# A change to a kernel

A Trainium2 kernel in raw Bass. Each change is traced through the code before it is run; then its result is given, and at the end why.

## The inputs

From the reference program:

~~~python
D_MODEL = 1024
BATCH = 1
SEQ = 512
DEPTH = 1
D_MIX = D_MODEL
DN_WIDTH = D_MIX // 2
DN_HEAD_K = 128
DN_HEAD_V = 128
DN_HEADS = DN_WIDTH // DN_HEAD_V
CONV_WIDTH = 4
CHUNK = 64
DF_WIDTH = D_MIX - DN_WIDTH
DF_HEAD_QK = 64
DF_HEAD_V = 2 * DF_HEAD_QK
DF_HEADS = DF_WIDTH // DF_HEAD_V
Q_BLOCK = 128
EPS = 1e-6
DN_QK = DN_HEADS * DN_HEAD_K
DN_V = DN_HEADS * DN_HEAD_V
DF_QK = DF_HEADS * 2 * DF_HEAD_QK
DF_V = DF_HEADS * DF_HEAD_V
COL_SIZES = (DN_QK, DN_QK, DN_V, DN_V, DN_HEADS, DN_HEADS, DF_QK, DF_QK, DF_V, DF_V)
IN_COLS = sum(COL_SIZES)
COL_OFFSETS = tuple(int(o) for o in np.cumsum(COL_SIZES)[:-1])
N_META = 16
D_FF = 2816
RET_HEADS = 4
RET_DK = 256
RET_DV = 512
RET_CHUNK = 128
ATT_HEADS = 8
ATT_DH = 128
IDX_HEADS = 8
IDX_DH = 64
TOPK_MAX = 256
DSA_QBLOCK = 32
ROPE_THETA = 10000.0
RET_QK = RET_HEADS * RET_DK
RET_V = RET_HEADS * RET_DV
ATT_W = ATT_HEADS * ATT_DH
IDX_Q = IDX_HEADS * IDX_DH
D_IN = sum(IN_SPLITS)
_drawn_inputs = setup_inputs
def setup_inputs(seed=0):
    out = dict(first_inputs(seed))
    for name, value in second_inputs(seed + 1).items():
        if name != "x":
            out[name + "_2"] = value
    return out
def setup_inputs(seed=0):
    import zlib
    import numpy as np
    out = dict(_drawn_inputs(seed))
    spreads = {}
    factors = {'q_gain': 2.765,
     'k_gain': 3.041,
     'lambda_q1': 8.0,
     'lambda_k1': 8.0,
     'lambda_k2': 21.64,
     'df_out_gain': 2.93,
     'ffn1_norm_2': 5.893,
     'mix_norm_2': 4.23,
     'ffn2_norm_2': 7.811,
     'final_norm_2': 8.269,
     'lambda_q2': 3.98}
    for name, (base, spread) in spreads.items():
        noise = np.random.default_rng([zlib.crc32(name.encode()), seed]).standard_normal(out[name].shape)
        drawn = base * np.exp(spread * noise) if base else spread * noise
        out[name] = __import__('jax').numpy.asarray(drawn.astype(out[name].dtype))
    for name, factor in factors.items():
        out[name] = (out[name] * factor).astype(out[name].dtype)
    return out
~~~

## The kernel

This version passes the check below. Parts that the changes do not touch are left out, as marked.

~~~python
from contextlib import ExitStack
import numpy as np
import concourse.bass as bass
from concourse import mybir
F32 = mybir.dt.float32
F32R = mybir.dt.float32r
ALU = mybir.AluOpType
ACT = mybir.ActivationFunctionType
AX = mybir.AxisListType
P = 128
D = 1024
KD = D // P
# ... lines 13 to 29 left out
RET_H = 4
# ... lines 31 to 41 left out
SQUARES_BEFORE_LAST = 1 + 3 * KD + RET_H * 8
SQUARES_BEFORE = [1, 1 + KD, 1 + 2 * KD + RET_H * 8]
# ... lines 44 to 47 left out
def results():
    r = []
    add = lambda key, blocks=0: r.append((key, blocks))
# ... lines 51 to 137 left out
    for hd in range(RET_H):
# ... lines 139 to 148 left out
        if hd + 1 < RET_H:
# ... lines 150 to 153 left out
        if hd + 1 < RET_H:
            add(("rn", hd))
    add(("gr", 0), 1)
    add(("rn", RET_H - 1))
    for j in range(1, GR_EARLY):
        add(("gr", j), 1)
    for j in range(KD):
        add(("wr", RET_H - 1, j), j % 2)
    for j in range(GR_EARLY, KD):
        add(("gr", j), 1)
    for j in range(KD):
        add(("mx", j), 1)
    ffn_results(add, 2)
    add(("norm", 5))
    return r
def ffn_jobs():
    jobs = []
    for p in range(1, KF // 2):
        jobs.append(("gate", p))
        if p % ROUND == 0:
            jobs += [("down", p // ROUND - 1, d) for d in range(KD // 2)]
        jobs.append(("up", p))
    return jobs
ROUND = 4
ROUNDS = KF // 2 // ROUND
REST = KF - 2 * ROUND * ROUNDS
JOBS = ffn_jobs()
MIX = 3
MIX_JOBS = [("rq", hd) for hd in range(1, RET_H)] + [("rg", hd, p) for hd in range(RET_H) for p in range(2)]
# ... lines 183 to 188 stand in the diff
RAWS = ["A11", "A12", "A22"]
SUMS = ["S1", "S2", "S3", "S4"]
BANKS = ["pa", "pe", "pb", "pc"]
FFN_RS = {1: 1, 2: 1}
SEEDS = ["P1", "P5", "P6", "P7"]
TOKEN_SUMS = ["T2", "T1", "T4", "T3"]
F_PARTS = ["B11", "B2", "T"]
PARTS_OF_FFN = len(F_PARTS) * ROUND * ROUNDS + REST
def f_part(i, pair, part):
    at = (i - 1) * PARTS_OF_FFN
    if pair < ROUND * ROUNDS:
        return at + len(F_PARTS) * pair + F_PARTS.index(part) + 1
    return at + len(F_PARTS) * ROUND * ROUNDS + 2 * (pair - ROUND * ROUNDS) + part + 1
def f_sum(i, pair):
    return (i - 1) * ROUND * ROUNDS + pair + 1
def job_at(i, n):
    return JOB_START[i] + n
def kept_at(job):
    return 2 * MIX_JOBS.index(job)
def product_at(i, n, name):
    return len(PRODUCTS) * job_at(i, n) + PRODUCTS.index(name) + 1
def operand_at(i, n, name):
    return len(OPERANDS) * job_at(i, n) + OPERANDS.index(name) + 1
def raw_low_at(i, n, name):
    return len(RAWS) * job_at(i, n) + RAWS.index(name) + 1
def sum_at(i, n, name):
    return len(SUMS) * job_at(i, n) + SUMS.index(name) + 1
def seed_at(i, n, name):
    return len(SEEDS) * job_at(i, n) + SEEDS.index(name) + 1
# ... lines 218 to 312 left out
    pair, r = divmod(s, PAIR_STEPS)
    return pair, r % 2, r // 2
def att_head(s):
    pair, j, _ = att_step(s)
# ... lines 317 to 338 left out
def fill_places():
    units, complete = {}, {}
    for g in range(ATT_H // 2):
        todo = projection_units(g + 1)
        cost, places, before = sum(u[3] for u in todo), PAIR_STEPS, 0
        for u in todo:
# ... lines 345 to 347 left out
            if u[0][0] != "ao" and (u is todo[-1] or todo[todo.index(u) + 1][0] != u[0]):
# ... lines 349 to 355 left out
TURNED = {k: i + 1 for i, k in enumerate(ROTATED)}
# ... lines 357 to 359 left out
for _key, _ in RESULTS:
# ... lines 361 to 366 left out
    elif _key in [("ho", i) for i in LATE_HEADS]:
        _p = (6 + LATE_HEADS.index(_key[1]), 1)
# ... lines 369 to 376 left out
    elif _key[0] in BANKS:
        _p = (BANKS.index(_key[0]) + (2 * (_key[2] % 2) if _key[0] in ("pb", "pc") else 0), 1)
# ... lines 379 to 412 left out
    elif _key[0] == "rn" and _key[1] + 1 < RET_H:
# ... lines 414 to 453 left out
def operand_place(i, n, name):
    o = (len(OPERANDS) * n + OPERANDS.index(name)) % (2 * RING)
# ... lines 456 to 485 left out
def rotations():
    pos = np.arange(TT, dtype=np.float32)
    def table(d, copies, signed):
        inv = np.float32(ROPE_THETA) ** (-np.arange(0, d, 2, dtype=np.float32) / np.float32(d))
        angle = (pos[:, None] * inv[None, :].astype(np.float32)).astype(np.float32).T
        cos, sin = np.cos(angle), np.sin(angle)
        cos = np.concatenate([cos] * copies)
        sin = np.concatenate([sin * (-1 if signed and k % 2 == 0 else 1) for k in range(copies)])
        return [cos, sin]
    t = table(128, 2, True) + table(64, 4, True) + table(256, 1, False)
    return np.ascontiguousarray(np.stack(t).transpose(1, 0, 2).astype(np.float32))
def retention_decay():
    out = np.zeros((P, RET_H, TT), np.float64)
    k, q = np.arange(P)[:, None], np.arange(TT)[None, :]
    for hd in range(RET_H):
# ... lines 501 to 513 left out
        self.engine, self.sem, self.count, self.last = engine, sem, 0, None
    def own(self, ins):
        self.count += 1
        ins.then_inc(self.sem, 1)
        self.last = (self.sem, self.count)
    def sig(self, ins, sem, value):
        ins.then_inc(sem, 1)
        self.last = (sem, value)
    def sync(self):
        self.engine.wait_ge(*self.last)
def build(nc, w_dram, x_dram, meta_dram, const_dram, small_dram, rot_dram, dec_dram, out_dram):
    with ExitStack() as ctx:
        def sb(name, shape, dt=F32, scope=ctx):
            return scope.enter_context(nc.sbuf_tensor(name, shape, dt))
        def sem(name):
            return ctx.enter_context(nc.semaphore(name))
# ... lines 530 to 555 left out
        with ExitStack() as scope:
# ... lines 557 to 559 left out
            t2_raw = sb("mix_sums", [P, KD // 2, 4, T // 2], F32, scope)
# ... lines 561 to 604 left out
        with ExitStack() as mix:
# ... lines 606 to 643 left out
            rqk_hi = mb("rqk_hi", [P, 4, TT], F32R)
            rqk_lo = mb("rqk_lo", [P, 4, TT], F32R)
# ... lines 646 to 725 left out
        s_gate = sem("gate_used")
        s_sigm = sem("att_gate_made")
        s_dec = sem("decay_loaded")
        s_rst = sem("ret_score_decayed")
        s_rsthi = sem("ret_score_hi_made")
        s_rstlo = sem("ret_score_lo_made")
        s_rqkhi = sem("ret_rotated_hi_made")
        s_rqklo = sem("ret_rotated_lo_made")
        s_rvhi = sem("ret_values_hi_made")
        s_y = sem("y_made")
        s_gained = sem("final_gain_in")
        s_rotd = sem("ret_rotated")
        s_rtt = sem("ret_rotation_loaded")
        s_out = sem("out_stored")
        s_hout = sem("h_stored")
        s_hback = sem("h_loaded")
        s_yaout = sem("att_out_stored")
        s_yaback = sem("att_out_loaded")
        s_kept = [sem(f"job_outputs_stored{i}") for i in range(2)]
        s_rql = sem("ret_queries_loaded")
# ... lines 746 to 752 stand in the diff
        kept_dram = nc.dram_tensor("kept", (P, 2 * len(MIX_JOBS), T), F32, kind="Internal").ap()
        h_dram = nc.dram_tensor("h_kept", (P, KD, T), F32, kind="Internal").ap()
        ya_dram = nc.dram_tensor("ya_kept", (P, KD, T), F32, kind="Internal").ap()
        def ret_scores(buffer, kt):
            at = sum(RET_WIDTHS[:kt])
            return buffer[:, at:at + RET_WIDTHS[kt]]
        residual_squares = [square[0][:], rs[0][:]]
        rs0, squares0 = dsz[:, 0, :], [dqk[:, k, :] for k in range(KD)]
        def out_made(a, k):
            return OUT_MADE[a] + sum(k1 <= k for _, k1 in OUT_PARTS[a])
        def halves(ap):
            return ap.rearrange("p (a c) -> p a c", a=2)
        def weight_part(i, n, name):
            if name in SUMS:
                return slot(("wx" if name == "S3" else "wy", i))[:, 0:512]
            b = FFN_FIRST[i] + 2 * n + (name[1] == "2")
            return w_raw[b % RING][:, (name[2] == "2") * 512:(name[2] == "2") * 512 + 512]
        def wait_kept(eng, n):
            eng.wait_ge(s_kept[n % 2], 16 * (n // 2 + 1))
        def staged(n):
# ... lines 773 to 775 left out
        def wait_f(eng, i, p, j):
# ... lines 777 to 779 left out
            n = JOBS.index(("up", p))
# ... lines 781 to 807 left out
        dnv = lambda name, n: n * len(DNV) + DNV.index(name) + 2
        block = ctx.enter_context(nc.Block())
        @block.sync
        def _(sp):
# ... lines 812 to 837 left out
            for a, (c0, c1) in enumerate(LAST_COLS):
# ... lines 839 to 842 left out
        def _(act):
# ... lines 844 to 903 left out
            def operand_high(i, n, name):
                j, cols = operand_place(i, n, name)
                o = len(OPERANDS) * n + OPERANDS.index(name)
# ... lines 907 to 1240 left out
            def rotate(key, half, w, heads=None):
                i = rot[0]
                wait_result(act, key)
                if i >= 2:
                    act.wait_ge(s_turned, i - 1)
                else:
                    act.wait_ge(s_sqd, made["sq"] - KD)
                for p in heads or range(0, P, 2 * half):
                    for a, b in ((p, p + half), (p + half, p)):
                        if w == T:
                            ins = nc.scalar.activation(square[i % 2][a:a + half, 0:T], slot(key)[b:b + half, 0:T], ACT.Copy)
                        else:
                            ins = nc.scalar.activation(halves(square[i % 2][:])[a:a + half], ps_all(key)[b:b + half], ACT.Copy)
                        A.own(ins) if (p, a) != (P - 2 * half, P - half) else A.sig(ins, s_rot, i + 1)
                rot[0] += 1
            ahead(("ik",))
            rsqrt(("norm", 2), 1.0 / D, TT)
            rotate(("ik",), 32, T, (64,))
            for j in range(4):
                x_high(2, 2 * j, 0, x2_hi)
                ahead(("iq", j))
                rotate(("iq", j), 32, T)
# ... lines 1263 to 1268 left out
            def projected(key):
                name, g = key[0], key[1]
                if name in ("aq", "ak"):
                    rotate(key, 64, T if name == "aq" else TT)
# ... lines 1273 to 1338 left out
                ahead(("ao", j))
                if j:
                    att_out_away(j - 1)
            att_out_away(KD - 1)
            def sigmoid(j):
                if j - 2 >= GR_EARLY:
                    act.wait_ge(s_gate, j - 1)
                copy_out(("gr", j), gates_kept[:, j, :] if j < GR_EARLY else square[j % 2][:, 0:T], ACT.Sigmoid)
            def keys_out(hd, j):
                copy_out(("rk", hd, j), rk_raw[:, j, :], w=TT)
            def rotated_high(hd, a):
                act.wait_ge(s_rotd, 2 * hd + a + 1)
                w = (T, TT)[a]
                for c in range(2):
                    A.sig(nc.scalar.activation(rqk_hi[:, 2 * a + c, 0:w], xt[c][:, 0:w], ACT.Copy), s_rqkhi, 4 * hd + 2 * a + c + 1)
            def values_out(hd):
                for i in range(2):
                    wait_result(act, ("rv", hd, i))
                    A.sig(nc.scalar.activation(rv[:, 2 * i:2 * i + 2, :].rearrange("p a c -> p (a c)"),
# ... lines 1358 to 1380 stand in the diff
                values_out(0)
                operand_high(i, 0, "A22")
                turn(i, 1)
                for n in range(len(MIX_JOBS)):
# ... lines 1385 to 1390 stand in the diff
                    if nxt:
                        operand_high(i, n + 1, "S1")
                    if n:
                        wait_evac(act, ("pb", i, n - 1))
                    copy_on(spare[:, 0:half], "pe", i, n, "P5")
                    if nxt:
                        operand_high(i, n + 1, "S2")
                    for taken in FREE["pc", i, n]:
                        wait_evac(act, taken)
                    copy_on(slot(("pc", i, n))[:, 0:half], "pb", i, n, "P6")
                    if nxt:
                        operand_high(i, n + 1, "A12")
                        operand_high(i, n + 1, "S3")
                    if n:
                        wait_evac(act, ("pe", i, n - 1))
                    copy_on(spare[:, HALF:HALF + half], "pc", i, n, "P7")
                    if nxt:
                        operand_high(i, n + 1, "S4")
                        operand_high(i, n + 1, "A22")
                    if n + 2 < len(MIX_JOBS):
                        turn(i, n + 2)
                made["w"], made["stop"] = FFN_FIRST[i] + FFN_BLOCKS[i], FFN_FIRST[2]
                w_split(made["w"] + RING - 1)
            def gates_in(hd):
                for p, buffer in enumerate((rg_early, rg_late)):
                    at = kept_at(("rg", hd, p))
                    wait_kept(act, at // 2)
                    act.dma_start(buffer[:], kept_dram[:, at:at + 2, :]).then_inc(s_rgl[p], 16)
            def queries_in(hd):
                at = kept_at(("rq", hd))
                wait_kept(act, at // 2)
                for j in range(2):
                    act.dma_start(square[j][:, 0:T], kept_dram[:, at + j, :]).then_inc(s_rql, 16)
            act.dma_start(rt_rot[:], rot_dram[:, 4:6]).then_inc(s_rtt, 16)
# ... lines 1425 to 1430 stand in the diff
                    w_split(BLOCK["rv", hd, 2] + RING + 1)
                    values_out(hd)
                    w_split(BLOCK["rv", hd, 2] + RING + 3)
                for kt in range(NQ):
                    act.wait_ge(s_rst, 5 * hd + kt + 1)
                    A.sig(nc.scalar.activation(ret_scores(rst_hi, kt), xt[kt % 2][:, 0:RET_WIDTHS[kt]], ACT.Copy),
                          s_rsthi, NQ * hd + kt + 1)
                act.wait_ge(s_rst, 5 * hd + 5)
                act.wait_ge(s_last, hd + 1)
                A.sig(nc.scalar.activation(rvm_parts[32:32 + M, :], rvm[0:M, :], ACT.Copy), s_rvmhi, 2 * hd + 1)
# ... lines 1441 to 1454 stand in the diff
                    for n in range(len(MIX_JOBS) - 2, len(MIX_JOBS)):
# ... lines 1456 to 1461 stand in the diff
                    nc.scalar.activation(buffer[:], buffer[:], ACT.Silu).then_inc(s_rgs, 1)
                if hd + 1 == RET_H:
                    for k in range(0, KD, 2):
                        act.dma_start(h[:, k:k + 2, TQ], h_dram[:, k:k + 2, :]).then_inc(s_hback, 16)
# ... lines 1466 to 1471 stand in the diff
            act.dma_start(ya_early[:], ya_dram[:, 0:GATES_KEPT, :]).then_inc(s_yaback, 16)
            act.dma_start(ya_late[:, 0:KD - GATES_KEPT, :], ya_dram[:, GATES_KEPT:KD, :]).then_inc(s_yaback, 16)
            made["table"] = None
            for j in range(1, GR_EARLY):
                ahead(("gr", j))
                sigmoid(j)
            for j in range(KD):
                ahead(("wr", RET_H - 1, j))
            for j in range(GR_EARLY, KD):
                ahead(("gr", j))
                if j == GR_EARLY:
                    x_high(2, 0, M, merged_hi)
                sigmoid(j)
                x_high(1, j - 1, M, merged_hi)
            x_high(1, KD - 1, M, merged_hi)
            for j in range(KD):
                ahead(("mx", j))
                if j:
                    x_high(1, j - 1, M)
# ... lines 1491 to 1499 left out
            for a, (c0, c1) in enumerate(LAST_COLS):
# ... lines 1501 to 1512 left out
        def _(dve):
            V = Own(dve, s_v)
            made = {"rs": 0, "x": 0, "acc": 0}
            def split(makers, c0=0, k0=0, hi=x_hi, lo=x_lo, ks=None):
                d0 = c0 if hi is x_hi else 0
                ks = ks or range(k0, k0 + len(makers))
                def low(m, k):
                    dve.wait_ge(s_xhi, m + 1)
                    V.sig(nc.vector.tensor_tensor(lo[:, k, d0:], xt[m % 2][:, c0:TT],
                                                  hi[:, k, d0:].bitcast(F32), ALU.subtract), s_xlo, m + 1)
                for i, maker in enumerate(makers):
# ... lines 1524 to 1550 left out
            for k in range(KD):
# ... lines 1552 to 1554 left out
                nc.vector.scalar_tensor_tensor(mixed_lo[:, k, :], h[:, k, TQ], sml("norm_gain", k), mixed_hi[:, k, :].bitcast(F32),
                                               ALU.mult, ALU.subtract).then_inc(s_ulo, 1)
# ... lines 1557 to 1570 left out
            def normed_low(k):
                dve.wait_ge(s_xhi, k + 1)
                V.sig(nc.vector.tensor_tensor(x_lo[:, k, M:TT], xt[k % 2][:, M:TT], x_hi[:, k, M:TT].bitcast(F32), ALU.subtract),
# ... lines 1574 to 1590 left out
            for j in range(12):
                if j == 11:
                    b = BLOCK[("ab",)]
                    dve.wait_ge(s_lo, LO_PIECES * (whole(b) + 1))
                    for i, w in enumerate((w_hi, w_lo)):
# ... lines 1596 to 1727 left out
            for n in range(NQ):
                tok = slice(n * P, n * P + P)
                if n == 1:
                    V.sync()
                    wait_evac(dve, ("lam",))
                    V.own(nc.vector.scalar_tensor_tensor(lamt[:, 4:5], lamt[:, 2:3], LAMBDA_INIT, lamt[:, 3:4], ALU.add, ALU.subtract))
# ... lines 1734 to 1737 left out
                V.own(nc.vector.tensor_tensor(DTt[:], heads(slot(("gcb", n))[:, 0:T]), per_token(sm[:, 0, n, :]), ALU.subtract))
# ... lines 1739 to 1764 left out
                for l in range(5):
# ... lines 1766 to 1774 left out
                    V.sig(nc.vector.tensor_tensor(U[:], U[:], heads(slot(("dU", n, l))[:, 0:T]), ALU.subtract), *evac_at(("dU", n, l)))
# ... lines 1776 to 1791 left out
                for c in range(2):
# ... lines 1793 to 1795 left out
                    if i:
                        wait_result(dve, ("wS", n, c))
                        V.sig(nc.vector.tensor_tensor(vnew[rr], u[rr], heads(slot(("wS", n, c))[rr, 0:T]), ALU.subtract), *evac_at(("wS", n, c)))
# ... lines 1799 to 1836 left out
            def x_low(j, c0):
                m = made["x"] - 1
                dve.wait_ge(s_xhi, m + 1)
                V.sig(nc.vector.tensor_tensor(x_lo[:, j, c0:TT], xt[m % 2][:, c0:TT], x_hi[:, j, c0:TT].bitcast(F32), ALU.subtract), s_xlo, m + 1)
            def x_sums(i, pair, c0):
                b11, b12, b21, b22 = (ts_raw[:, pair, t, 0:(TT - c0) // 2] for t in range(4))
                dve.wait_ge(s_tcopy, (i - 1) * KD + 2 * pair + 2)
                V.own(nc.vector.tensor_tensor(b22, b22, b12, ALU.subtract))
                V.own(nc.vector.tensor_tensor(b12, b12, b11, ALU.subtract))
                V.sync()
                V.own(nc.vector.tensor_tensor(b11, b22, b11, ALU.add))
                V.sync()
                V.sig(nc.vector.tensor_tensor(b21, b21, b11, ALU.subtract), s_tsum, (i - 1) * KD // 2 + pair + 1)
            def x_sums_low(i, pair, c0):
                half, at = (TT - c0) // 2, (i - 1) * KD // 2 + pair + 1
                dve.wait_ge(s_thi, at)
                V.sig(nc.vector.tensor_tensor(ts_lo[:, pair, :, 0:half], ts_raw[:, pair, :, 0:half],
                                              ts_hi[:, pair, :, 0:half].bitcast(F32), ALU.subtract), s_tlo, at)
# ... lines 1855 to 1889 left out
            def sum_low(i, n, name):
                j, cols = operand_place(i, n, name)
                dve.wait_ge(s_ohi, operand_at(i, n, name))
                V.sig(nc.vector.tensor_tensor(w_lo[j][:, cols], weight_part(i, n, name), w_hi[j][:, cols].bitcast(F32), ALU.subtract),
# ... lines 1894 to 1903 left out
            def second_sums(i, n):
                sum_low(i, n, "S1")
                weight_sum(i, n, "S2", weight_part(i, n, "S1"), weight_part(i, n, "A11"), ALU.subtract)
                weight_sum(i, n, "S3", weight_part(i, n, "A11"), slot(("wx", i))[:, 0:512], ALU.subtract)
            def third_sum(i, n):
                sum_low(i, n, "S2")
                weight_sum(i, n, "S4", weight_part(i, n, "A12"), weight_part(i, n, "S2"), ALU.subtract)
            def ffn(i, c0):
# ... lines 1912 to 1958 left out
                for n, job in enumerate(JOBS):
# ... lines 1960 to 1992 left out
                for j in range(2):
                    p, f = KF // 2 - 1, REST - 2 + j
                    dve.wait_ge(s_fhi, f_part(i, p, j))
                    V.sig(nc.vector.tensor_tensor(f_lo[:, f, 0:width], xt[j][:, 0:width], f_hi[:, f, 0:width].bitcast(F32), ALU.subtract),
# ... lines 1997 to 2025 left out
                for j in range(KD - 1 if i == 2 else KD):
                    down(("down", i, j), j, 0, w)
                    if i == 1:
# ... lines 2029 to 2031 left out
                        nc.vector.scalar_tensor_tensor(x_lo[:, j, :], h[:, j, :], sml("mix_gain", j), x_hi[:, j, :].bitcast(F32),
                                                       ALU.mult, ALU.subtract).then_inc(s_ulo, 1)
# ... lines 2034 to 2085 left out
            for j in range(5):
# ... lines 2087 to 2095 left out
                for k in ks:
                    dve.wait_ge(s_xhi, m0 + k + 1)
                    V.sig(nc.vector.tensor_tensor(x2_lo[:, k, :], xt[(m0 + k) % 2][:], x2_hi[:, k, :].bitcast(F32), ALU.subtract),
# ... lines 2099 to 2165 left out
            for s in range(ATT_STEPS + 3):
# ... lines 2167 to 2187 left out
                if s >= 3:
                    e = s - 3
                    n, key = att_step(e)[2], ("AV", e)
                    dve.wait_ge(s_athi, e + 1)
                    V.sig(nc.vector.tensor_tensor(att_lo[:, att_head(e), n * P:n * P + P], slot(key)[:, 0:P],
                                                  att_hi[:, att_head(e), n * P:n * P + P].bitcast(F32), ALU.subtract), *evac_at(key))
                for _ in range(TOP_WITHIN.get(s, 0)):
                    top([3])
                for key, _ in filled(s):
                    projected(key)
                for _ in range(TOP_BEHIND.get(s, 0)):
                    top([3])
                if s == ADMIT_STEP:
                    admit(3)
            dve.wait_ge(s_sigm, 1)
            for j in range(KD):
                key = ("ao", j)
                wait_result(dve, key)
                V.sig(nc.vector.tensor_tensor(ya[j], slot(key)[:, 0:T], ga[j], ALU.mult), *evac_at(key))
            V.own(nc.vector.memset(rstm_parts[:].bitcast(F32), 0.0))
            V.sig(nc.vector.memset(rvm_parts[:].bitcast(F32), 0.0), s_last, 1)
            for pair in range(KD // 2):
                both = slice(2 * pair, 2 * pair + 2)
# ... lines 2211 to 2217 stand in the diff
                else:
                    for j in range(2):
                        wait_evac(dve, (name, hd, j))
                x1, x2 = (square[j][:, 0:T] if name == "rq" else rk_raw[:, j, :] for j in range(2))
# ... lines 2222 to 2240 stand in the diff
                    dve.wait_ge(s_rvhi, 2 * hd + i + 1)
                    V.sig(nc.vector.tensor_tensor(rv_lo[:, part, :].rearrange("p a c -> p (a c)"), slot(key)[:, :],
                                                  rv[:, part, :].bitcast(F32).rearrange("p a c -> p (a c)"), ALU.subtract), *evac_at(key))
                dve.wait_ge(s_rvm, hd + 1)
                V.sig(nc.vector.tensor_tensor(rvm[0:M, :], slot(("rv", hd, 2))[0:M, 0:T], rvm[0:M, :], ALU.add), *evac_at(("rv", hd, 2)))
            def mix_sum_low(pair):
                dve.wait_ge(s_t2hi, pair + 1)
                nc.vector.tensor_tensor(t2_lo[:, pair], t2_raw[:, pair], t2_hi[:, pair].bitcast(F32), ALU.subtract).then_inc(s_t2lo, 1)
            def mixer_jobs():
                i, half, spare = MIX, T // 2, rs[(made["rs"] + 1) % 2]
                p5, u3 = spare[:, 0:half], spare[:, HALF:HALF + half]
                def last_quarter(n):
# ... lines 2253 to 2265 stand in the diff
                dve.wait_ge(s_hout, 16 * KD // 2)
                values_low(0)
                dve.wait_ge(s_yaout, 16 * KD)
                for n in range(len(MIX_JOBS)):
                    nxt = n + 1 < len(MIX_JOBS)
                    pa, pe, pb = ((bank, i, n) for bank in ("pa", "pe", "pb"))
                    if n:
                        last_quarter(n - 1)
                    V.sync()
                    if nxt:
                        first_sum(i, n + 1)
                        second_sums(i, n + 1)
                        third_sum(i, n + 1)
                    if n >= 2:
                        wait_kept(dve, n - 2)
                    dve.wait_ge(s_prod, product_at(i, n, "P2"))
                    V.sig(nc.vector.tensor_copy(staged(n)[:, 0, 0:half], slot(pa)[:, 0:half]), *evac_at(pa))
                    if nxt:
                        sum_low(i, n + 1, "S3")
                    dve.wait_ge(s_seed, seed_at(i, n, "P7"))
                    V.sig(nc.vector.tensor_tensor(staged(n)[:, 1, half:T], slot(pe)[:, 0:half], u3, ALU.add), *evac_at(pe))
                    if nxt:
                        sum_low(i, n + 1, "S4")
                    if n + 2 == len(MIX_JOBS):
                        V.sync()
                        for key in (("wx", i), ("wy", i)):
# ... lines 2292 to 2297 stand in the diff
                wait_result(dve, key)
                if hd == 0:
                    V.sig(nc.vector.tensor_copy(yr[:, j, :], slot(key)[:, 0:T]), *evac_at(key))
                else:
                    V.sig(nc.vector.tensor_tensor(yr[:, j, :], yr[:, j, :], slot(key)[:, 0:T], ALU.add), *evac_at(key))
            mixer_jobs()
            for hd in range(RET_H):
                if hd:
                    values_low(hd)
                    for j in range(WR_EARLY):
                        ret_out(hd - 1, j)
                dve.wait_ge(s_dec, 16 * (hd + 1))
                def score_low(kt):
                    dve.wait_ge(s_rsthi, NQ * hd + kt + 1)
                    V.sig(nc.vector.tensor_tensor(ret_scores(rst_lo, kt), xt[kt % 2][:, 0:RET_WIDTHS[kt]], ret_scores(rst_hi, kt).bitcast(F32),
                                                  ALU.subtract), s_rstlo, NQ * hd + kt + 1)
                V.sync()
                for kt in range(NQ + 1):
                    key = ("rs", hd, kt)
                    wait_result(dve, key)
                    w, d0 = T - max(kt * P - M, 0), (0 if kt else M)
                    if kt < NQ:
                        ins = nc.vector.tensor_tensor(xt[kt % 2][:, 0:w], slot(key)[:, 0:w], dec[:, d0:d0 + w], ALU.mult)
                    else:
                        ins = nc.vector.tensor_tensor(rstm[0:M, 0:w], slot(key)[0:M, 0:w], dec[0:M, 0:w], ALU.mult)
                    V.sig(ins, *evac_at(key))
                    V.sync()
                    dve.sem_inc(s_rst, 1)
                    if kt:
                        score_low(kt - 1)
                        V.sync()
                V.own(nc.vector.tensor_copy(rstm_parts[0:M, :], rstm[0:M, :]))
                V.own(nc.vector.tensor_copy(rstm_parts[64:64 + M, :], rstm[0:M, :]))
                V.sync()
                V.own(nc.vector.tensor_tensor(rstm_parts[32:32 + M, :], rstm[0:M, :], rstm_parts[0:M, :].bitcast(F32), ALU.subtract))
                dve.wait_ge(s_rvmhi, 2 * hd + 2)
                V.sig(nc.vector.tensor_tensor(rvm_parts[64:64 + M, :], rvm[0:M, :], rvm_parts[0:M, :].bitcast(F32), ALU.subtract),
                      s_last, hd + 2)
                if hd:
                    for j in range(WR_EARLY, KD):
# ... lines 2338 to 2344 stand in the diff
                    V.sync()
                    V.sig(nc.vector.tensor_tensor(square[0][:, 0:T], ret_y[:, d, :], ret_y[:, d, :], ALU.mult), s_acc, made["acc"] + 1)
# ... lines 2347 to 2352 stand in the diff
                        V.own(nc.vector.tensor_tensor(ret_y[:, 2 * p + j, :], ret_y[:, 2 * p + j, :], gates[:, j, :], ALU.mult))
                V.sync()
                def normed_out(d):
                    def maker(dst, m):
                        r = made["rs"]
                        if d == 0:
                            dve.wait_ge(s_rs, r + 1)
                        V.sig(nc.vector.tensor_tensor(dst, ret_y[:, d, :], rs[r % 2][:, 0:T], ALU.mult), s_xt, m + 1)
                    return maker
                split([normed_out(d) for d in range(4)], M, 0, y_hi, y_lo)
                V.sync()
                dve.sem_inc(s_rsd, 1)
                made["rs"] += 1
            for j in range(KD):
                ret_out(RET_H - 1, j)
            dve.wait_ge(s_yaback, 32)
            def merge(j):
                def maker(dst, m):
                    wait_evac(dve, ("gr", j))
# ... lines 2372 to 2383 left out
        def _(pe):
# ... lines 2385 to 2395 left out
            def sums(key, n, w, ones="ones"):
# ... lines 2397 to 2418 left out
            def dense(key, parts, x=(x_hi, x_lo), made_before=None, order=range(KD), made=s_xlo, halfway=None):
# ... lines 2420 to 2424 left out
                for i, k in enumerate(order):
# ... lines 2426 to 2446 left out
            for j in range(12):
                dense(("qkv", j), [(0, 0, T)], unscaled, made_before=0 if j == 0 else None, made=s_ulo,
                      halfway=norm_sum if j == 2 else None)
                for i in norms_after(j):
                    sums(("hn", i), 1, T)
# ... lines 2452 to 2463 left out
            for i in norms_after(12):
                sums(("hn", i), 1, T)
# ... lines 2466 to 2477 left out
            def aside():
# ... lines 2479 to 2500 left out
                for i in norm_at(p, 1):
                    sums(("hn", 8 + i), 1, T, "ones64")
                for i, first in HO_POINT.items():
                    if p == first + 1:
                        sums(("ho", i), 1, T)
# ... lines 2506 to 2534 left out
            for i, name in enumerate(("tri", "suffix")):
# ... lines 2536 to 2608 left out
            for j in range(4):
                out_part(j, 0, 1)
                if j % 2:
                    sums(("ho", LATE_HEADS[j // 2]), 1, T)
# ... lines 2613 to 2625 left out
            def product(i, n, name, half, source):
                operand = OPERANDS[PRODUCTS.index(name)]
# ... lines 2628 to 2642 left out
            def ffn(i, parts):
# ... lines 2644 to 2653 left out
                def f_and_x(n, job, name, k):
# ... lines 2655 to 2663 left out
                    return [a[:, k, TOKEN_SUMS.index(token_sum[name]), 0:half] for a in (ts_hi, ts_lo)]
                for n, job in enumerate(JOBS):
# ... lines 2666 to 2694 left out
                for a, (first, end) in enumerate(LAST_COLS):
# ... lines 2696 to 2859 left out
            def mix_tokens(n, name, k):
# ... lines 2861 to 2866 left out
                return [a[:, k, TOKEN_SUMS.index(token_sum[name]), :] for a in (t2_hi, t2_lo)]
# ... lines 2868 to 2872 left out
            for hd in range(RET_H):
# ... lines 2874 to 2877 left out
                pe.wait_ge(s_rqklo, 4 * hd + 4)
                for kt in range(NQ + 1):
# ... lines 2880 to 2883 left out
                    for d in range(2):
                        m = mm3(out, (rqk_hi[:, 2 + d, keys], rqk_lo[:, 2 + d, keys]), (rqk_hi[:, d, q0:T], rqk_lo[:, d, q0:T]), d == 0, d == 1)
# ... lines 2886 to 2889 left out
                if hd + 1 < RET_H:
# ... lines 2891 to 2906 left out
            total(("rn", RET_H - 1), 8, T)
            for j in range(1, GR_EARLY):
                dense(("gr", j), SEQ, (x2_hi, x2_lo))
            for j in range(KD):
                ret_out(RET_H - 1, j)
            xlo[0] += 4 * RET_H
# ... lines 2913 to 2919 left out
        def _(pool):
            def low(j, p, pieces=1):
                piece = slice(p * 1024 // LO_PIECES, (p + 1) * 1024 // LO_PIECES)
                nc.gpsimd.tensor_tensor(w_lo[j][:, piece], w_raw[j][:, piece], w_hi[j][:, piece].bitcast(F32),
                                        ALU.subtract).then_inc(s_lo, pieces)
            def raw_low(i, n, name):
                j, cols = operand_place(i, n, name)
                pool.wait_ge(s_ohi, operand_at(i, n, name))
                nc.gpsimd.tensor_tensor(w_lo[j][:, cols], weight_part(i, n, name), w_hi[j][:, cols].bitcast(F32),
                                        ALU.subtract).then_inc(s_rlo, 1)
            G = Own(pool, s_p)
            def f_sums(i, p, half):
                raw = fo_raw[:, p % ROUND, :, 0:half]
                b11, b12 = xt[0][:, 0:half], xt[0][:, half:2 * half]
                b21, b22 = xt[1][:, 0:half], xt[1][:, half:2 * half]
                wait_f(pool, i, p, 0)
                wait_f(pool, i, p, 1)
                G.own(nc.gpsimd.tensor_tensor(raw[:, 5], b22, b12, ALU.subtract))
                G.own(nc.gpsimd.tensor_tensor(raw[:, 3], b12, b11, ALU.subtract))
                G.sync()
                G.own(nc.gpsimd.tensor_tensor(raw[:, 4], raw[:, 5], b11, ALU.add))
                G.sync()
                G.sig(nc.gpsimd.tensor_tensor(raw[:, 6], b21, raw[:, 4], ALU.subtract), s_fsum, f_sum(i, p))
            def f_low(dst, src, high, at):
                pool.wait_ge(s_fhi, at)
                G.sig(nc.gpsimd.tensor_tensor(dst, src, high.bitcast(F32), ALU.subtract), s_flo, at)
# ... lines 2946 to 2955 left out
            def x_sums(i, pair, half):
                b11, b12, b21, b22 = (ts_raw[:, pair, t, 0:half] for t in range(4))
                pool.wait_ge(s_tcopy, (i - 1) * KD + 2 * pair + 2)
                G.own(nc.gpsimd.tensor_tensor(b22, b22, b12, ALU.subtract))
                G.own(nc.gpsimd.tensor_tensor(b12, b12, b11, ALU.subtract))
                G.sync()
                G.own(nc.gpsimd.tensor_tensor(b11, b22, b11, ALU.add))
                G.sync()
                G.sig(nc.gpsimd.tensor_tensor(b21, b21, b11, ALU.subtract), s_tsum, (i - 1) * KD // 2 + pair + 1)
# ... lines 2965 to 2974 left out
                    gate, up = before_job(n, "gate"), before_job(n, "up")
                    if nxt:
                        raw_low(i, n + 1, "A11")
                    if gate is not None:
                        for j in range(2):
                            pool.wait_ge(s_fsilu, (i - 1) * KF + 2 * gate + j + 1)
                            nc.gpsimd.tensor_tensor(square[j][:, 0:2 * half], square[j][:, 0:2 * half], rs[r % 2][:, 0:2 * half],
                                                    ALU.mult).then_inc(s_scaled, 1)
                    if up is not None and up < ROUND * ROUNDS:
                        f_sums(i, up, half)
                    if up is not None:
                        f_lows(i, up, half)
                    if nxt:
                        raw_low(i, n + 1, "A12")
                        raw_low(i, n + 1, "A22")
            def mix_sums(pair):
                b11, b12, b21, b22 = (t2_raw[:, pair, t, :] for t in range(4))
                pool.wait_ge(s_t2raw, pair + 1)
                G.own(nc.gpsimd.tensor_tensor(b22, b22, b12, ALU.subtract))
                G.own(nc.gpsimd.tensor_tensor(b12, b12, b11, ALU.subtract))
# ... lines 2995 to 3003 stand in the diff
                        raw_low(MIX, n, name)
            pool.wait_ge(s_halfhi, 1)
            for p in range(LO_PIECES):
                if p == LO_PIECES // 2:
                    pool.wait_ge(s_hi, 1)
                low(0, p)
            for b in range(1, BLOCKS):
                i = ffn_of(b)
                if i is None:
                    pool.wait_ge(s_hi, whole(b) + 1)
                    if any(0 <= b - FFN_FIRST[f] - FFN_BLOCKS[f] < KD for f in (1, 2)):
                        pieces = -(-REST * LO_PIECES // KD)
                        for p in range(pieces):
                            low(b % RING, p, 1 if p < pieces - 1 else LO_PIECES - pieces + 1)
                        continue
                    for p in range(LO_PIECES):
                        low(b % RING, p)
                elif b == FFN_FIRST[MIX]:
                    mixer_jobs()
                elif b == FFN_FIRST[i]:
                    ffn(i, (0, M)[i - 1], FFN_RS[i])
def stream(inp):
# ... lines 3026 to 3099 left out
    for hd in range(RET_H):
# ... lines 3101 to 3103 left out
        if hd + 1 < RET_H:
# ... lines 3105 to 3107 left out
    ret_out(RET_H - 1)
# ... lines 3109 to 3159 left out
~~~

## The check

Each version is built for the chip and then run in the instruction-level simulator with its race detector on. The run must end, and the outputs must be finite and agree with the reference within bounds. A version can fail by a data race, a semaphore race, a deadlock, NaN or inf, wrong values, a read of memory that it has not written, or a refusal by the build. The simulator fills memory that was never written with NaN and refuses most reads of bytes that still belong to an earlier tile. The race detector takes semaphore waits and drains, with what follows from them, as order. Queue order serves between TensorE's matmuls and transposes, except in the row-tile case below; on another engine it does not order a compute instruction's write after an earlier compute instruction's read, whatever the distance. It also counts as data races, when nothing orders them, two engines on one PSUM bank and 32-partition quadrant, reads included; two matmuls from different row tiles of one tiling mode into one bank and quadrant; and two Pool instructions in which different Q7 cores both read or both write the same 16 partitions, the cores being counted from each operand's start partition. A wait on an engine's compute instruction covers its earlier compute instructions. Most reads of SBUF or PSUM bytes last written under another tensor's name are refused, padding included.

## Change 1, to the kernel above

~~~diff
--- before.py
+++ after.py
@@ -183,6 +183,9 @@
 JOBS_OF = {1: JOBS, MIX: MIX_JOBS, 2: JOBS}
 JOB_START = {1: 0, MIX: len(JOBS), 2: len(JOBS) + len(MIX_JOBS)}
 WR_EARLY = 2
+ROTATE_HIGH = (3, 6)
+ROTATION = ("products", "sums", "lows")
+SUMS_ON_VECTOR = 2
 GR_EARLY = 3
 PRODUCTS = ["P1", "P5", "P6", "P2", "P7", "P3", "P4"]
 OPERANDS = ["A11", "S1", "S2", "A12", "S3", "S4", "A22"]
@@ -746,7 +749,7 @@
         s_rgl = [sem(f"ret_gates_loaded{i}") for i in range(2)]
         s_rgs = sem("ret_gate_silu_made")
         s_t2raw = sem("mix_x_joined")
-        s_t2sum = sem("mix_sums_made")
+        s_t2sum = [sem(f"mix_sums_made{i}") for i in range(KD // 2)]
         s_t2hi = sem("mix_sums_hi_made")
         s_t2lo = sem("mix_sums_lo_made")
         rvm = const[:, CAUSAL:N_KEPT]
@@ -1358,23 +1361,22 @@
                                                slot(("rv", hd, i))[:, :], ACT.Copy), s_rvhi, 2 * hd + i + 1)
                 A.sig(nc.scalar.activation(rvm[0:M, :], slot(("rv", hd, 2))[32:32 + M, 0:T], ACT.Copy), s_rvm, hd + 1)
             def mix_sum_high(pair):
-                act.wait_ge(s_t2sum, pair + 1)
+                act.wait_ge(s_t2sum[pair], 1)
                 nc.scalar.activation(t2_hi[:, pair], t2_raw[:, pair], ACT.Copy).then_inc(s_t2hi, 1)
             def mixer_jobs():
                 i, half, spare = MIX, T // 2, rs[(made["rs"] + 1) % 2]
                 keys_out(0, 0)
                 w_split(BLOCK["rk", 0, 0] + RING)
-                rotated_high(0, 0)
+                mix_sum_high(0)
                 keys_out(0, 1)
                 w_split(FFN_FIRST[i] - 1)
                 turn(i, 0)
-                rotated_high(0, 1)
+                mix_sum_high(1)
                 operand_high(i, 0, "A11")
                 operand_high(i, 0, "S1")
-                mix_sum_high(0)
                 operand_high(i, 0, "S2")
                 operand_high(i, 0, "A12")
-                for pair in range(1, KD // 2):
+                for pair in range(2, KD // 2):
                     mix_sum_high(pair)
                 operand_high(i, 0, "S3")
                 operand_high(i, 0, "S4")
@@ -1385,6 +1387,8 @@
                     nxt = n + 1 < len(MIX_JOBS)
                     if nxt:
                         operand_high(i, n + 1, "A11")
+                    if n in ROTATE_HIGH:
+                        rotated_high(0, ROTATE_HIGH.index(n))
                     for taken in FREE["pb", i, n]:
                         wait_evac(act, taken)
                     copy_on(slot(("pb", i, n))[:, 0:half], "pa", i, n, "P1")
@@ -1425,6 +1429,7 @@
             act.dma_start(dec[:], dec_dram[:, 0]).then_inc(s_dec, 16)
             act.wait_ge(s_yaout, 16 * KD)
             mixer_jobs()
+            queries_in(1)
             gates_in(0)
             for hd in range(RET_H):
                 if hd:
@@ -1441,14 +1446,12 @@
                 A.sig(nc.scalar.activation(rvm_parts[0:M, :], rvm[0:M, :], ACT.Copy), s_rvmhi, 2 * hd + 2)
                 if hd + 1 < RET_H:
                     act.dma_start(dec[:], dec_dram[:, hd + 1]).then_inc(s_dec, 16)
-                    queries_in(hd + 1)
                     ahead(("rk", hd + 1, 0))
                     keys_out(hd + 1, 0)
                     ahead(("rk", hd + 1, 1))
                     keys_out(hd + 1, 1)
                     w_split(BLOCK["rk", hd + 1, 1] + RING)
-                    for a in range(2):
-                        rotated_high(hd + 1, a)
+                    rotated_high(hd + 1, 0)
                 else:
                     ahead(("gr", 0))
                 if hd == 0:
@@ -1456,6 +1459,8 @@
                         wait_kept(act, n)
                 for d in range(4):
                     copy_out(("ry", hd, d), ret_y[:, d, :])
+                if hd + 1 < RET_H:
+                    rotated_high(hd + 1, 1)
                 made["table"] = None
                 for p, buffer in enumerate((rg_early, rg_late)):
                     act.wait_ge(s_rgl[p], 16 * (hd + 1))
@@ -1466,6 +1471,8 @@
                     sigmoid(0)
                     ahead(("gr", 1))
                 rsqrt(("rn", hd), 1.0 / T, T)
+                if hd + 2 < RET_H:
+                    queries_in(hd + 2)
                 x_high(4, 0, M, y_hi)
                 if hd + 1 < RET_H:
                     gates_in(hd + 1)
@@ -2211,7 +2218,7 @@
                 nc.vector.tensor_tensor(t2_raw[:, pair].rearrange("p (j a) c -> p j (a c)", j=2), x2_hi[:, both, TQ].bitcast(F32),
                                         x2_lo[:, both, TQ].bitcast(F32), ALU.add).then_inc(s_t2raw, 1)
             dve.wait_ge(s_rtt, 16)
-            def rotate(hd, a):
+            def rotate(hd, a, steps=ROTATION):
                 name, w = (("rq", T), ("rk", TT))[a]
                 if name == "rq" and hd:
                     dve.wait_ge(s_rql, 32 * hd)
@@ -2222,19 +2229,31 @@
                 o1, o2 = xt[0][:, 0:w], xt[1][:, 0:w]
                 cos, sin = rt_rot[:, 0, TT - w:TT], rt_rot[:, 1, TT - w:TT]
                 V.sync()
-                V.own(nc.vector.tensor_tensor(o1, x1, cos, ALU.mult))
-                V.own(nc.vector.tensor_tensor(o2, x2, cos, ALU.mult))
-                V.own(nc.vector.tensor_tensor(x2, x2, sin, ALU.mult))
-                V.own(nc.vector.tensor_tensor(x1, x1, sin, ALU.mult))
-                V.sync()
-                V.own(nc.vector.tensor_tensor(o1, o1, x2, ALU.subtract))
-                V.sig(nc.vector.tensor_tensor(o2, o2, x1, ALU.add), s_rotd, 2 * hd + a + 1)
-                V.sync()
-                for c, o in enumerate((o1, o2)):
-                    n = 4 * hd + 2 * a + c + 1
-                    dve.wait_ge(s_rqkhi, n)
-                    V.sig(nc.vector.tensor_tensor(rqk_lo[:, 2 * a + c, 0:w], o, rqk_hi[:, 2 * a + c, 0:w].bitcast(F32), ALU.subtract),
-                          s_rqklo, n)
+                if "products" in steps:
+                    V.own(nc.vector.tensor_tensor(o1, x1, cos, ALU.mult))
+                    V.own(nc.vector.tensor_tensor(o2, x2, cos, ALU.mult))
+                    V.own(nc.vector.tensor_tensor(x2, x2, sin, ALU.mult))
+                    V.own(nc.vector.tensor_tensor(x1, x1, sin, ALU.mult))
+                    V.sync()
+                if "sums" in steps:
+                    V.own(nc.vector.tensor_tensor(o1, o1, x2, ALU.subtract))
+                    V.sig(nc.vector.tensor_tensor(o2, o2, x1, ALU.add), s_rotd, 2 * hd + a + 1)
+                    V.sync()
+                if "lows" in steps:
+                    for c, o in enumerate((o1, o2)):
+                        n = 4 * hd + 2 * a + c + 1
+                        dve.wait_ge(s_rqkhi, n)
+                        V.sig(nc.vector.tensor_tensor(rqk_lo[:, 2 * a + c, 0:w], o, rqk_hi[:, 2 * a + c, 0:w].bitcast(F32), ALU.subtract),
+                              s_rqklo, n)
+            def mix_sums(pair):
+                b11, b12, b21, b22 = (t2_raw[:, pair, t, :] for t in range(4))
+                V.sync()
+                V.own(nc.vector.tensor_tensor(b22, b22, b12, ALU.subtract))
+                V.own(nc.vector.tensor_tensor(b12, b12, b11, ALU.subtract))
+                V.sync()
+                V.own(nc.vector.tensor_tensor(b11, b22, b11, ALU.add))
+                V.sync()
+                V.sig(nc.vector.tensor_tensor(b21, b21, b11, ALU.subtract), s_t2sum[pair], 1)
             def values_low(hd):
                 for i in range(2):
                     key, part = ("rv", hd, i), slice(2 * i, 2 * i + 2)
@@ -2253,13 +2272,15 @@
                     pc = ("pc", i, n)
                     dve.wait_ge(s_prod, product_at(i, n, "P4"))
                     V.sig(nc.vector.tensor_copy(staged(n)[:, 1, 0:half], slot(pc)[:, 0:half]), *evac_at(pc))
-                rotate(0, 0)
-                rotate(0, 1)
+                dve.wait_ge(s_t2raw, KD // 2)
+                for pair in range(SUMS_ON_VECTOR):
+                    mix_sums(pair)
+                mix_sum_low(0)
                 first_sum(i, 0)
                 second_sums(i, 0)
-                mix_sum_low(0)
+                mix_sum_low(1)
                 third_sum(i, 0)
-                for pair in range(1, KD // 2):
+                for pair in range(SUMS_ON_VECTOR, KD // 2):
                     mix_sum_low(pair)
                 sum_low(i, 0, "S3")
                 sum_low(i, 0, "S4")
@@ -2292,6 +2313,8 @@
                             dve.sem_inc(evac_at(key)[0], 1)
                     dve.wait_ge(s_prod, product_at(i, n, "P3"))
                     V.sig(nc.vector.tensor_tensor(staged(n)[:, 0, half:T], slot(pb)[:, 0:half], p5, ALU.add), *evac_at(pb))
+                    if 1 <= n <= 6:
+                        rotate(0, (n - 1) // 3, ROTATION[(n - 1) % 3])
                 last_quarter(len(MIX_JOBS) - 1)
             def ret_out(hd, j):
                 key = ("wr", hd, j)
@@ -2338,7 +2361,7 @@
                         ret_out(hd - 1, j)
                 if hd + 1 < RET_H:
                     rotate(hd + 1, 0)
-                    rotate(hd + 1, 1)
+                    rotate(hd + 1, 1, ROTATION[:2])
                 V.own(nc.vector.memset(square[1][:, 0:T], 0.0))
                 for d in range(4):
                     wait_evac(dve, ("ry", hd, d))
@@ -2347,6 +2370,8 @@
                     V.sync()
                     V.sig(nc.vector.tensor_tensor(square[1][:, 0:T], square[1][:, 0:T], square[0][:, 0:T], ALU.add), s_acc, made["acc"] + 2)
                     made["acc"] += 2
+                if hd + 1 < RET_H:
+                    rotate(hd + 1, 1, ROTATION[2:])
                 for p, gates in enumerate((rg_early, rg_late)):
                     dve.wait_ge(s_rgs, 2 * hd + p + 1)
                     for j in range(2):
@@ -2995,9 +3020,9 @@
                 G.sync()
                 G.own(nc.gpsimd.tensor_tensor(b11, b22, b11, ALU.add))
                 G.sync()
-                G.sig(nc.gpsimd.tensor_tensor(b21, b21, b11, ALU.subtract), s_t2sum, pair + 1)
+                G.sig(nc.gpsimd.tensor_tensor(b21, b21, b11, ALU.subtract), s_t2sum[pair], 1)
             def mixer_jobs():
-                for pair in range(KD // 2):
+                for pair in range(SUMS_ON_VECTOR, KD // 2):
                     mix_sums(pair)
                 for n in range(len(MIX_JOBS)):
                     for name in RAWS:
~~~

### Trace

1. Hunks in the diff's order.
 - Constants `ROTATE_HIGH = (3, 6)`, `ROTATION` and `SUMS_ON_VECTOR = 2`.
 - `s_t2sum` becomes four semaphores, one per pair.
 - ACT `mix_sum_high` waits `s_t2sum[pair] >= 1`. The two `rotated_high(0, a)` leave the prologue, and `mix_sum_high(0)` and `(1)` take their places.
 - ACT calls `rotated_high(0, 0)` in job 3 and `rotated_high(0, 1)` in job 6 (`rqk_hi`, `xt`).
 - ACT `queries_in(1)` comes right after the jobs (`square`, `s_rql`). The in-loop call goes, and `queries_in(hd + 2)` follows `rsqrt(("rn", hd))`.
 - ACT `rotated_high(hd + 1, 1)` moves behind the four `ry` copies.
 - VectorE `rotate` gains `steps`. A VectorE `mix_sums` is added for pairs 0 and 1 (`t2_raw`).
 - VectorE runs the head-0 rotation in jobs 1 to 6. For later heads the key lows come after the squares.
 - Pool `mix_sums` covers only pairs 2 and 3.

2. New sums on VectorE. `t2_raw` is written with `.then_inc(s_t2raw, 1)` four times, and `dve.wait_ge(s_t2raw, KD // 2)` waits for 4. Each pair then does b22-=b12, b12-=b11, sync, b11=b22+b11, sync, b21-=b11. The last one increments `s_t2sum[pair]` to 1. Its completion covers the earlier writes, because a wait on an engine's compute instruction covers its earlier compute instructions. Pool starts at pair 2 with `s_t2raw >= 3`, so the two engines touch disjoint pairs.

3. Can one `s_t2sum` wait be met by another increment? A single semaphore would have mixed VectorE and Pool. Now each has exactly one increment, pairs 0 and 1 from VectorE and 2 and 3 from Pool. `s_t2hi` is still incremented by ACT in pair order 0, 1, 2, 3, and VectorE calls the lows in the same order. No ambiguity.

4. Inside `mix_sums` the first op reads b12 and the second overwrites it with no wait between. By the stated rule that write is not ordered after the read. The base has the same shape in code that certainly runs: `o2 = x2*cos` directly followed by `x2 = x2*sin` in `rotate`, and `b22 -= b12` then `b12 -= b11` on Pool. Those runs pass the detector. Both ops stream the same bytes at the same offsets, so the new instance gives the detector the same pattern. This stays a small residual rather than a proof.

5. Prologue cycle? ACT order is keys_out(0,0), w_split, high(0), keys_out(0,1), w_split, turn, high(1), A11, S1, S2, A12, high(2), high(3). VectorE order is sums 0, sums 1, low 0, first_sum, second_sums (needs S1 high), low 1, third_sum (needs S2 high), lows 2 and 3.
 - high(0) and high(1) need only VectorE's first two sums, which wait on nothing from ACT's `mixer_jobs` in the printed lines.
 - low 0 needs high(0), which precedes S1.
 - high(2) needs Pool, whose `mixer_jobs` follows the low pieces of block FFN_FIRST-1. The high for that block is made by `w_split(FFN_FIRST[i] - 1)`, earlier on ACT.
 No cycle.

6. Rotation in the jobs. `(n-1)//3, (n-1)%3` gives n=1 query products, n=2 sums (`s_rotd`=1), n=3 query lows, n=4 key products, n=5 sums (`s_rotd`=2), n=6 key lows. ACT in job 3 waits `s_rotd >= 1`, set at the end of VectorE's job 2, and in job 6 waits for 2, set at the end of job 5. Does VectorE's job 2 need anything from ACT's job 3? It needs `S1..S4` highs for job 3, made in ACT's job 2, plus P7's seed and P3 of job 2. All precede ACT's job 3. VectorE's job-3 lows wait `s_rqkhi >= 2`, issued near the top of ACT's job 3, before the P1 seed. Job 6 is the same with 4. There are 11 jobs (3+8), so both places are inside the loop. No deadlock.

7. `xt` across the split. Job 4's products overwrite `xt[0]` and `xt[1]` after job 3's lows read them. Each `rotate` call starts with `V.sync()`, and the last signalled op then lies after those lows. ACT's read of `xt` was waited for through `s_rqkhi`. Between products and sums (jobs 1-2, 4-5) the printed VectorE and ACT job code touches weights, `staged`, `spare` and `t2`, not `xt`. Pool's `f_sums` on `xt` belongs to the ffn only. The score ops after the jobs follow a `V.sync()` as well.

8. Could `staged(n)` be `rg_*`, or be `square` or `rk_raw`, which are now live during the jobs? Its body is left out. ACT waits for the last two stores directly before `copy_out(..., ret_y[:, d, :])`, while `gates_in(0)` overwrites `rg_*` after waiting only for jobs 3 and 4. That fits two halves of `ret_y`. `rqk_hi`, `rqk_lo` and `rt_rot` had to survive the jobs before as well. `rk_raw` and `square` only now have to stay intact past the start of the jobs, and their placement against `t2_hi`/`t2_lo` is left out, so that stays open.

9. `queries_in(1)` overwrites `square[0:2]`. Earlier readers are the head-0 products and sums. ACT's `rotated_high(0, 0)` waited `s_rotd >= 1`, signalled by the op `o2 + x1` that reads `square[0]`, with the `x2` reader before it. Ordered. Source: `rq` 1 is job 0 and `wait_kept(act, 0)` wants `s_kept[0] >= 16`. Store 2 cannot be issued before store 0 has finished, because VectorE runs `wait_kept(dve, n - 2)` before staging job 2. So 16 is unambiguous.

10. `queries_in(hd + 2)` versus the squares. VectorE accumulates in `square[1]` from `square[0]`, PE sums it for `("rn", hd)`, and ACT's `rsqrt` consumes that result. The DMA therefore follows the PE read and VectorE's last write. For `s_rql`, `rotate(1, 0)` waits 32 and ACT waits for its `s_rotd` in `rotated_high(1, 0)` before issuing `queries_in(2)`. The next wait is 64, and likewise 96. The Trainium skill's DMA page warns of two DMAs sharing a semaphore. Here each wait is for the full count with nothing further in flight.

11. Does the early load get clobbered by the memset? At hd=0 VectorE runs `rotate(1, 0)` and `rotate(1, 1, products+sums)` before `memset(square[1])`. The sync after the key sums comes after the query reads of `square`. At hd=1 the same holds with `s_rql >= 64`. hd=2 loads nothing, and head 3's load was made at hd=1.

12. Deferred key lows. After the key sums VectorE waits for the `ry` evacuations, which ACT does before `rotated_high(hd + 1, 1)`. ACT then waits `s_rotd = 2(hd+1)+2`, already signalled, and VectorE's lows wait for `s_rqkhi`. VectorE's `s_rgs` wait comes later, matching ACT's Silu. `xt` keeps o1 and o2 meanwhile, since memset and squares use `square` and `ret_y` only. `normed_out` writes `xt` after the gate products and a `V.sync()`, so it is behind the lows. PE's `s_rqklo >= 4*hd + 4` gates only the next head's scores. `rn` depends on `s_acc`, signalled before the lows.

13. `rk_raw` reuse: `keys_out(1, 0)` follows `rotated_high(0, 1)` (`s_rotd >= 2`), and for later heads it follows `rotated_high(hd, 1)` of the previous iteration. `rqk_hi` is rewritten after ACT has seen all five decayed scores (`s_rst >= 5*hd + 5`), so PE's reads are over.

14. Semaphores: three more against the 256 on the core, of which some are reserved. The total is not printed, and the growth is small. The new VectorE ops are plain fp32 SBUF ops on all partitions and legal.

15. Weighing: no printed line leads to a failure. The riskiest new access is the early DMA into `square` after the jobs, closed by `act.wait_ge(s_rotd, ...)` in `rotated_high(0, 0)`. Residual risk lies in the WAR pattern of step 4 and the unseen placement of `rk_raw`, `square` and the `t2` buffers. The forecast is a pass.

Verdict before the run: it passes the check (chance of passing: 80 in 100).

### Result

The version passed the check. It also gave the right result on a Trainium2 chip.

## Why change 1 passed

A near version failed with a semaphore race:

~~~text
SemaphoreRace: Pool (I-25226) increments semaphore 211:mix_sums_made from 2 to 3 and is not ordered after Activation (I-3375)'s wait for it >= 2, which can be met by DVE (I-8091) (incremented it to 2) and also by this update: on hardware the wait may pass after either.
~~~

From that version to this one:

~~~diff
--- before.py
+++ after.py
@@ -750,5 +750,5 @@
         s_rgs = sem("ret_gate_silu_made")
         s_t2raw = sem("mix_x_joined")
-        s_t2sum = sem("mix_sums_made")
+        s_t2sum = [sem(f"mix_sums_made{i}") for i in range(KD // 2)]
         s_t2hi = sem("mix_sums_hi_made")
         s_t2lo = sem("mix_sums_lo_made")
@@ -1362,5 +1362,5 @@
                 A.sig(nc.scalar.activation(rvm[0:M, :], slot(("rv", hd, 2))[32:32 + M, 0:T], ACT.Copy), s_rvm, hd + 1)
             def mix_sum_high(pair):
-                act.wait_ge(s_t2sum, pair + 1)
+                act.wait_ge(s_t2sum[pair], 1)
                 nc.scalar.activation(t2_hi[:, pair], t2_raw[:, pair], ACT.Copy).then_inc(s_t2hi, 1)
             def mixer_jobs():
@@ -2254,5 +2254,5 @@
                 V.own(nc.vector.tensor_tensor(b11, b22, b11, ALU.add))
                 V.sync()
-                V.sig(nc.vector.tensor_tensor(b21, b21, b11, ALU.subtract), s_t2sum, pair + 1)
+                V.sig(nc.vector.tensor_tensor(b21, b21, b11, ALU.subtract), s_t2sum[pair], 1)
             def values_low(hd):
                 for i in range(2):
@@ -3021,5 +3021,5 @@
                 G.own(nc.gpsimd.tensor_tensor(b11, b22, b11, ALU.add))
                 G.sync()
-                G.sig(nc.gpsimd.tensor_tensor(b21, b21, b11, ALU.subtract), s_t2sum, pair + 1)
+                G.sig(nc.gpsimd.tensor_tensor(b21, b21, b11, ALU.subtract), s_t2sum[pair], 1)
             def mixer_jobs():
                 for pair in range(SUMS_ON_VECTOR, KD // 2):
~~~

The easiest place to break was the handover of the pair sums to Activation. The sums for pairs 0 and 1 are now made on DVE and those for pairs 2 and 3 on Pool, and neither engine's `mix_sums` waits for the other's sums. The only cross-engine wait in Pool's `mix_sums` is `pool.wait_ge(s_t2raw, pair + 1)`. DVE makes that count when it joins the raw parts, before its own sums, so it says nothing of those sums.

The near version kept one semaphore, with `act.wait_ge(s_t2sum, pair + 1)` on Activation. For pair 1 that waits for 2. In its run DVE made the 2 and Pool then went from 2 to 3, but nothing ordered Pool's increment after the wait or after the increments that the wait counted. With DVE's pair 0 done and Pool's pair 2 done first, the same count of 2 could release the copy of `t2_raw[:, 1]` while DVE was still changing it. That interleaving is not run. The message states the rule: the wait may pass after either increment.

This version has `s_t2sum = [sem(f"mix_sums_made{i}") for i in range(KD // 2)]`, four semaphores. DVE and Pool each signal `s_t2sum[pair], 1`, and Activation runs `act.wait_ge(s_t2sum[pair], 1)`. Each semaphore gets exactly one increment, from the engine that made that pair. That increment also covers the engine's earlier writes to the pair. The original kernel could share one semaphore because Pool alone made all four sums in order.

The trace in hindsight. The forecast was right. Step 3 decided it: it asked whether another increment could meet the wait, and noted that a single semaphore "would have mixed VectorE and Pool", which is the near version's fault. Step 15 ranks the DMA into `square` as riskiest, while the near run shows the shared count as the place that broke. The pass settles, for the simulator, step 4's read-then-overwrite doubt and step 8's doubt about `rk_raw` and `square`. The correct chip result agrees but proves no ordering. Step 8 rested on the left-out body of `staged` and guessed `ret_y`; step 10 took the `rn` chain partly from left-out lines.

To carry over. When part of a counted series of sums moves to a second engine, check whether the consumer's wait on the shared count can be met by the other engine's increments. If it can and nothing orders the two engines, giving each item its own semaphore, as here, is one cure.
